# A change to a kernel

A Trainium2 kernel in Tile. Each change is traced through the code before it is run; then its result is given, and at the end why.

## The inputs

From the reference program:

~~~python
D_MODEL = 1024
BATCH = 1
SEQ = 512
DEPTH = 1
CHUNK = 64
Q_BLOCK = 128
EPS = 1e-6
D_MIX = D_MODEL
M_HEADS = 4
M_WIDTH = D_MIX // 2
M_HEAD_DIM = M_WIDTH // M_HEADS
CONV_WIDTH = 4
A_HEADS = 4
A_WIDTH = D_MIX - M_WIDTH
A_HEAD_DIM = A_WIDTH // A_HEADS
A_QK_DIM = A_HEAD_DIM // 2
IN_SIZES = (2 * M_WIDTH, M_WIDTH, M_WIDTH, M_HEADS, M_HEADS, A_WIDTH, A_WIDTH, A_WIDTH)
IN_COLS = sum(IN_SIZES)
IN_SPLITS = tuple(int(s) for s in np.cumsum(IN_SIZES)[:-1])
N_GROUPS = 4
EXPERTS_PER_GROUP = 8
N_EXPERTS = N_GROUPS * EXPERTS_PER_GROUP
TOP_K = 2
D_EXPERT = D_MODEL // 2
MOE_BLOCK = 256
PLE_DIM = 256
MIX_WIDTH = D_MODEL
POOL_WIDTH = MIX_WIDTH // 2
POOL_WINDOWS = (2, 4, 8, 16)
N_POOL_GROUPS = len(POOL_WINDOWS)
POOL_GROUP = POOL_WIDTH // N_POOL_GROUPS
HEAD_DIM = 64
ATTN_WIDTH = MIX_WIDTH - POOL_WIDTH
N_Q_HEADS = ATTN_WIDTH // HEAD_DIM
N_KV_HEADS = 2
GQA_GROUP = N_Q_HEADS // N_KV_HEADS
KV_WIDTH = N_KV_HEADS * HEAD_DIM
WINDOW = 128
BLOCK = 128
def setup_inputs(seed=0):
    out = dict(first_inputs(seed))
    for name, value in second_inputs(seed + 1).items():
        if name != "x":
            out[name + "_2"] = value
    return out
def setup_inputs(seed=0):
    import zlib
    import numpy as np
    out = dict(_drawn_inputs(seed))
    spreads = {}
    factors = {'norm1_w': 2.843,
     'b_igate': 64.0,
     'conv_b': 4.494,
     'm_norm_w': 3.349,
     'q_norm_w': 5.755,
     'k_norm_w': 4.75,
     'lambda_q1': 5.272,
     'a_norm_w': 3.881,
     'norm2_w': 3.847,
     'b_group': 6.177,
     'b_expert': 4.472,
     'attn_sinks_2': 200.0,
     'ln1_b_2': 2.889,
     'ln2_b_2': 3.154,
     'b_ple_gate_2': 8.0}
    for name, (base, spread) in spreads.items():
        noise = np.random.default_rng([zlib.crc32(name.encode()), seed]).standard_normal(out[name].shape)
        drawn = base * np.exp(spread * noise) if base else spread * noise
        out[name] = __import__('jax').numpy.asarray(drawn.astype(out[name].dtype))
    for name, factor in factors.items():
        out[name] = (out[name] * factor).astype(out[name].dtype)
    return out
~~~

## The kernel

This version passes the check below. Parts that the changes do not touch are left out, as marked.

~~~python
import math
from contextlib import ExitStack
import concourse.bass as bass
import concourse.tile as tile
from concourse import mybir
from concourse._compat import with_exitstack
F32 = mybir.dt.float32
F32R = mybir.dt.float32r
I32 = mybir.dt.int32
U32 = mybir.dt.uint32
AF = mybir.ActivationFunctionType
ALU = mybir.AluOpType
AX = mybir.AxisListType
PSUM = bass.MemoryType.PSUM
S, D = 512, 1024
NT = 4
EPS = 1e-6
BIG = 1e30
WB = 2112
N_WARM = 14
LAMBDA_INIT = 0.8 - 0.6 * math.exp(0.0)
@with_exitstack
def hybrid_moe_block(ctx: ExitStack, tc: tile.TileContext, A, out):
    nc = tc.nc
    V, P, T, G = nc.vector, nc.scalar, nc.tensor, nc.gpsimd
    def bcast(ap, n, offset=0):
        return bass.AP(tensor=ap.tensor, offset=ap.offset + offset, ap=[[0, 128], [1, n]])
    const = ctx.enter_context(tc.tile_pool(name="const", bufs=1))
    small = ctx.enter_context(tc.tile_pool(name="small", bufs=4))
    big = ctx.enter_context(tc.tile_pool(name="big", bufs=3))
# ... lines 31 to 41 stand in the diff
        return psp.tile(list(shape), F32, name=f"ps_{tag}", tag=tag, bufs=NPS[tag])
    def big_tile(shape, dt, name):
        return big.tile(shape, dt, name=name, tag="b16", bufs=3)
    def wload(parts, nk, n):
        raw = slot(cur["raw"][cur["n"] % 2])
        rv = raw[:, :nk * n].rearrange("p (k n) -> p k n", k=nk)
        o = 0
        for src, c, *ks in parts:
            if ks:
                nc.sync.dma_start(rv[:, ks[0]:ks[1]], src)
            else:
                nc.sync.dma_start(rv[:, :, o:o + c], src)
                o += c
        return rv
    def wsplit(rv, nk, n, by_head=False):
        hi = slot(cur["hi"][cur["n"] % 2], F32R)
        lo = slot(cur["lo"][cur["n"] % 2], F32R)
        cur["n"] += 1
        hv = hi[:, :nk * n].rearrange("p (k n) -> p k n", k=nk)
        lv = lo[:, :nk * n].rearrange("p (k n) -> p k n", k=nk)
        for h in range(2):
            s = slice(nk // 2 * h, nk // 2 * (h + 1))
            r_, h_, l_ = rv[:, s], hv[:, s], lv[:, s]
            if by_head:
                r_ = rv.rearrange("p k (g c d) -> p k g c d", g=2, c=2)[:, :, :, h]
                h_, l_ = [v.rearrange("p k (c g d) -> p k c g d", g=2, c=2)[:, :, h] for v in (hv, lv)]
            P.activation(h_, r_, AF.Copy)
            V.tensor_tensor(l_, r_, h_.bitcast(F32), op=ALU.subtract)
        return hv, lv
    def wblock(parts, nk=8, n=256):
        return wsplit(wload(parts, nk, n), nk, n)
# ... lines 73 to 76 left out
    def rsqrt(dst, xh, n):
        t = small.tile([128, n], I32, name=f"rsi{n}")
        V.tensor_scalar(t, xh.bitcast(I32), 1, None, op0=ALU.logical_shift_right)
        y = small.tile([128, n], F32, name=f"rsy{n}")
        V.tensor_scalar(y.bitcast(I32), t, -1.0, 1593268703.0, op0=ALU.mult, op1=ALU.add)
        a = small.tile([128, n], F32, name=f"rsa{n}")
        for it in range(3):
# ... lines 84 to 88 left out
            V.scalar_tensor_tensor(dst if it == 2 else y, a, 1.5, y, op0=ALU.subtract, op1=ALU.mult, reverse0=True)
# ... lines 90 to 95 left out
    es1 = ExitStack()
    pA = es1.enter_context(tc.tile_pool(name="pA", bufs=1))
    esx = ExitStack()
    px = esx.enter_context(tc.tile_pool(name="px", bufs=2))
    xts = []
    n1row = px.tile([128, D], F32, name="n1row", bufs=1)
# ... lines 102 to 104 left out
    for t in range(NT):
        xt = px.tile([128, D], F32, name="xt", bufs=4)
        nc.sync.dma_start(xt, x_in[:, t])
        xts.append(xt)
        if t == 1:
            nc.sync.dma_start(n1row, bcast(A["norm1_w"], D))
# ... lines 111 to 116 left out
    warm = bank("po")
    for _ in range(N_WARM):
        T.matmul(warm[:, :128], ones, ones, start=True, stop=True)
    jp = pA.tile([128, 128], I32)
    G.iota(jp, pattern=[[1, 128]], base=0, channel_multiplier=-1)
    ident = const.tile([128, 128], F32)
    V.tensor_scalar(ident, jp, 0.0, None, op0=ALU.is_equal)
    hTh = big_tile([128, 8, S], F32R, "hTh")
    hTl = big_tile([128, 8, S], F32R, "hTl")
    avt = big_tile([128, 2, NT, 512], F32, "avt")
# ... lines 127 to 131 left out
    def turn(src, t, dh, dl, nch=8, c0=0):
        for j in range(0, nch, 4):
# ... lines 134 to 137 left out
            P.activation(dh[:, c0 + j:c0 + j + 4, ts], pt, AF.Copy)
            V.tensor_tensor(dl[:, c0 + j:c0 + j + 4, ts], pt, dh.bitcast(F32)[:, c0 + j:c0 + j + 4, ts], op=ALU.subtract)
    for t in range(NT):
        xn = px.tile([128, D], F32, name="xn", bufs=4)
        ss = small.tile([128, 1], F32, name="ss")
        P.activation(xn, xts[t], AF.Square, accum_out=ss)
        rs = small.tile([128, 1], F32, name="rs")
        rsqrt(rs, half_ms(ss, D, EPS), 1)
        V.scalar_tensor_tensor(xn, xts[t], rs, n1row, op0=ALU.mult, op1=ALU.mult)
# ... lines 147 to 149 left out
    esx.close()
    wk = es1.enter_context(tc.tile_pool(name="wk", bufs=2, reuse_waits="tile"))
# ... lines 152 to 161 left out
    for nm, n in (("conv_w", 32), ("conv_b", 8), ("pool_scale_2", 4), ("norm2_w", 8)):
        a = A[nm]
        nc.sync.dma_start(vrow[r:r + n], bass.AP(tensor=a.tensor, offset=a.offset, ap=[[128, n], [1, 128]]))
        VC[nm] = r
        r += n
    for nm in ("m_norm_w", "a_norm_w"):
        a = A[nm]
        nc.sync.dma_start(vrow[r:r + 1], bass.AP(tensor=a.tensor, offset=a.offset, ap=[[128, 1], [1, 128]]))
        VC[nm] = r
        r += 1
    for nm in ("q_norm_w", "k_norm_w"):
        a = A[nm]
        nc.sync.dma_start(vrow[r:r + 1], bass.AP(tensor=a.tensor, offset=a.offset, ap=[[1, 1], [0, 2], [1, 64]]))
        VC[nm] = r
        r += 1
    cols = const.tile([128, NR], F32)
    def col(nm, i=0):
        c = VC[nm] + i
        return cols[:, c:c + 1]
    lam4 = pA.tile([128, 4, 64], F32)
    for i, nm in enumerate(("lambda_q1", "lambda_k1", "lambda_q2", "lambda_k2")):
        nc.sync.dma_start(lam4[:, i], bcast(A[nm], 64))
# ... lines 184 to 199 left out
    mv1 = slot(10)[:, :NT * 4 * 129].rearrange("p (t h d) -> p t h d", t=NT, h=4)
# ... lines 201 to 205 left out
    def qk_slab(hd, i):
        if hd not in qks:
            qks[hd] = slot(6 + hd)
        return qks[hd][:, i * S:(i + 1) * S]
    def hm_slab(chunk, i):
        pr = (chunk // 2 + 2) % 4
        if pr not in hms:
            hms[pr] = slot(6 + pr, F32R)
        j = 2 * (chunk % 2) + i
        return hms[pr][:, j * S:(j + 1) * S]
    def qk_units(c0, b, is_k, blk=None):
        blk = blk or wblock(wi(c0 + 256 * b, 256))
        qn = []
        for t in range(NT):
            ps = tok_proj(blk, t, 256)
            sq = wk.tile([128, 256], F32, name="sq")
            P.activation(sq, ps[:, :256], AF.Square)
            q = wk.tile([128, 4, 64], F32, name="qn", bufs=5)
            P.activation(q, ps[:, :256].rearrange("p (g d) -> p g d", g=4), AF.Copy)
            ss = small.tile([128, 4], F32, name="qss")
            V.tensor_reduce(ss, sq.rearrange("p (g d) -> p g d", g=4), axis=AX.X, op=ALU.add)
            ms = small.tile([128, 4], F32, name="qms")
            V.tensor_scalar(ms, ss, 0.5 / 64, 0.5 * EPS, op0=ALU.mult, op1=ALU.add)
            rs = small.tile([128, 4], F32, name="qrs")
            rsqrt(rs, ms, 4)
            G.tensor_tensor(q, q, rs[:, :, None].to_broadcast([128, 4, 64]), op=ALU.mult)
            qn.append(q)
            yield
        for h in range(2):
# ... lines 235 to 239 left out
            if is_k:
                for c in range(2):
                    o = qk_slab(hd, 1 + c)
                    cs, zs = slice(c * 64, c * 64 + 64), slice((1 - c) * 64, (1 - c) * 64 + 64)
                    G.memset(o[zs], 0.0)
                    P.activation(o[cs], ptf[cs], AF.Copy, scale=wqk[cs])
                    akT[hd, c] = o
            else:
                aqT[hd] = qk_slab(hd, 0)
                P.activation(aqT[hd], ptf, AF.Copy)
# ... lines 250 to 256 left out
    def av_dst(t, b, ps):
        P.activation(av[:, t, 256 * b:256 * b + 256], ps, AF.Copy)
    def mv_dst(t, b, ps):
        P.activation(mv1[:, t, 2 * b:2 * b + 2, :128], ps.rearrange("p (h d) -> p h d", h=2), AF.Copy)
    def mo_units(b):
        n = 256 if b == 0 else 264
        blk = wblock(wi(C_MO + 256 * b, n), n=n)
        for t in range(NT):
            ps = tok_proj(blk, t, n)
            th = wk.tile([128, 256], F32, name="sq")
            P.activation(th, ps[:, :256], AF.Tanh, scale=0.5)
# ... lines 268 to 271 left out
    def diff_units(h):
        po = bank("po", (128, NT, 128))
        r0s = small.tile([128, NT], F32, name="r0s")
        for t in range(NT):
            L = (t + 1) * 128
            ts = slice(t * 128, t * 128 + 128)
            nm = small.tile([128, 2], F32, name="nm")
            sm = small.tile([128, 2], F32, name="sm")
            p = []
            for c in range(2):
# ... lines 282 to 286 left out
                V.tensor_reduce(nm[:, c:c + 1], sc[:, :L], axis=AX.X, op=ALU.max, negate=True)
                pc = wk.tile([128, S], F32, name=f"p{c}")
                P.activation(pc[:, :L], sc[:, :L], AF.Exp, bias=nm[:, c:c + 1], accum_out=sm[:, c:c + 1])
                p.append(pc)
# ... lines 291 to 301 left out
            P.activation(aT[:, :t + 1], pt[:, :t + 1], AF.Copy)
            for j in range(t + 1):
                T.matmul(po[:, t], aT[:, j], av[:, j, h * 128:(h + 1) * 128], start=j == 0, stop=j == t)
        norm_turn(po, r0s, anc, EPS, 4 + h)
        yield
    def norm_turn(o, f, wcol, eps, chunk):
        ss = small.tile([128, NT], F32, name="qss")
        for t in range(NT):
            sq = wk.tile([128, 128], F32, name="nsq", bufs=1)
            P.activation(sq, o[:, t], AF.Square, scale=f[:, t:t + 1] if f is not None else 1.0, accum_out=ss[:, t:t + 1])
        ms = small.tile([128, NT], F32, name="qms")
        V.tensor_scalar(ms, ss, 0.5 / 128, 0.5 * eps, op0=ALU.mult, op1=ALU.add)
        rs = small.tile([128, NT], F32, name="qrs")
        rsqrt(rs, ms, NT)
        if f is not None:
            V.tensor_tensor(rs, rs, f, op=ALU.mult)
        pt = bank("pt", (128, 4, 128))
        on = wk.tile([128, NT, 128], F32, name="on", bufs=1)
        for t in range(NT):
            P.activation(on[:, t], o[:, t], AF.Copy, scale=rs[:, t:t + 1])
# ... lines 322 to 325 left out
        P.activation(hmTh[chunk], ptf, AF.Copy, scale=wcol)
        V.scalar_tensor_tensor(hmTl[chunk], ptf, wcol, hmTh[chunk].bitcast(F32), op0=ALU.mult, op1=ALU.subtract)
# ... lines 328 to 330 left out
    def gates():
# ... lines 332 to 335 left out
        P.activation(gt[:, 1], gt[:, 0], AF.Exp, scale=-1.0)
        P.activation(gt[:, 2], gt[:, 1], AF.Ln, bias=1.0)
        V.tensor_scalar(gt[:, 3], gf, 0.0, None, op0=ALU.min)
        V.tensor_tensor(gt[:, 3], gt[:, 3], gt[:, 2], op=ALU.subtract)
# ... lines 340 to 344 left out
        V.tensor_tensor(gcol, gi, pF, op=ALU.subtract)
# ... lines 346 to 360 left out
        P.activation(em, gt[:, 5], AF.Exp, scale=-1.0)
    mqk = {}
    def mlstm_proj_units(h):
        blk = wblock([(w_in[:, :, h * 128:(h + 1) * 128], 128), (w_in[:, :, 512 + h * 128:512 + (h + 1) * 128], 128)])
        for i in range(2):
# ... lines 366 to 368 left out
            P.activation(y, ps, AF.Identity, bias=col("conv_b", ch), scale=col("conv_w", 3 * 8 + ch))
# ... lines 370 to 374 left out
            P.activation(th, y, AF.Tanh, scale=0.5)
# ... lines 376 to 378 left out
    def mlstm_units(h):
# ... lines 380 to 386 left out
        for j in range(NT):
            n = S - 128 * j
            d = wk.tile([128, n], F32, name=f"D{j}", bufs=1)
# ... lines 390 to 395 left out
            PT.append(d)
# ... lines 397 to 402 left out
            da = small.tile([128, 1], F32, name="da")
            V.tensor_scalar(da, pn[:, 128:129], -1.0, em[:, t, h:h + 1], op0=ALU.mult, op1=ALU.max)
            V.tensor_scalar(da, pn[:, 128:129], da, None, op0=ALU.max)
            rd = small.tile([128, 1], F32, name="rd")
            V.reciprocal(rd, da)
            V.scalar_tensor_tensor(o[:, t], pn[:, :128], rd, tsg[:, t, h * 128:(h + 1) * 128],
                                   op0=ALU.mult, op1=ALU.mult)
            if t % 2:
                yield
        norm_turn(o, None, col("m_norm_w"), 4 * EPS, h)
        yield
    aq0 = qk_units(C_AQ, 0, False, blk0)
    next(aq0)
    pc0 = bank("pt")
    T.transpose(pc0[:, :r], vrow[:r], ident[:r, :r])
    V.tensor_copy(cols[:, :r], pc0[:, :r])
    wqk = const.tile([128, 1], F32)
    V.scalar_tensor_tensor(wqk, col("q_norm_w"), 0.125, col("k_norm_w"), op0=ALU.mult, op1=ALU.mult)
    for _ in range(3):
        next(aq0)
    ak0 = qk_units(C_AK, 0, True, wsplit(raw1, 8, 256))
    next(ak0), next(ak0), next(ak0)
    for _ in aq0:
        pass
    next(ak0)
    av0 = copy_units(C_AV, 0, av_dst)
    next(av0), next(av0), next(av0)
    for _ in ak0:
        pass
    for _ in av0:
# ... lines 433 to 439 stand in the diff
    lx = small.tile([128, 2], F32, name="lx")
    P.activation(lx, le, AF.Exp)
    V.scalar_tensor_tensor(neglam, lx[:, 1:2], LAMBDA_INIT, lx[:, 0:1], op0=ALU.subtract, op1=ALU.subtract)
    anc = const.tile([128, 1], F32)
    V.tensor_scalar(anc, col("a_norm_w"), 1.0 - LAMBDA_INIT, None, op0=ALU.mult)
    run_all(diff_units(0), qk_units(C_AQ, 1, False))
    run_all(diff_units(1), qk_units(C_AK, 1, True))
    run_all(copy_units(C_AV, 1, av_dst))
    run_all(diff_units(2), mo_units(1))
    gates()
    run_all(diff_units(3), mo_units(0))
    run_all(copy_units(C_MV, 0, mv_dst))
    run_all(copy_units(C_MV, 1, mv_dst))
    run_all(mlstm_proj_units(0))
    run_all(mlstm_units(0), mlstm_proj_units(1))
    run_all(mlstm_units(1), mlstm_proj_units(2))
    w_out = A["w_out"].rearrange("o (k p) n -> p (o k) n", p=128)
    x1 = big_tile([128, NT, D], F32, "x1")
    def wo_tile(w, ws, ks, t, c0, n):
        ps = bank("mm")
        ts = slice(t * 128, (t + 1) * 128)
        mm3(ps[:, :n], [hmTh[k][:, ts] for k in ks], [hmTl[k][:, ts] for k in ks],
            [w[0][:, i, ws:ws + n] for i in range(len(ks))], [w[1][:, i, ws:ws + n] for i in range(len(ks))])
        xs = x1[:, t, c0:c0 + n]
        V.tensor_tensor(xs, ps[:, :n], xs, op=ALU.add)
    def woA_units():
        for b in range(4):
            w = wblock([(w_out[:, 4:8, 256 * b:256 * b + 256], 256, 0, 4), (w_out[:, 0:2, 256 * b:256 * b + 256], 256, 4, 6)],
                       nk=6, n=256)
            for t in range(NT):
                wo_tile(w, 0, (4, 5, 6, 7, 0, 1), t, 256 * b, 256)
                yield
    run_all(mlstm_units(2), mlstm_proj_units(3))
    G.dma_start(x1, x_in)
    run_all(mlstm_units(3), woA_units())
    woB = wblock([(w_out[:, 2:4], D)], nk=2, n=D)
    es1.close()
    wg_d = A["w_gate"].rearrange("o e (k p) n -> (o e) p k n", p=128)
    wu_d = A["w_up"].rearrange("o e (k p) n -> (o e) p k n", p=128)
    wd_d = A["w_down"].rearrange("o e (k p) n -> (o e) p k n", p=128)
    chunk_src = []
    for pr in range(16):
        for src in (wg_d, wu_d):
            for kh in range(2):
                for e in (2 * pr, 2 * pr + 1):
                    chunk_src.append(src[e, :, 4 * kh:4 * kh + 4, :])
        for nh in range(2):
            for e in (2 * pr, 2 * pr + 1):
# ... lines 488 to 500 stand in the diff
            c = slot(held[-1])[:, :2048].rearrange("p (k n) -> p k n", k=4)
            nc.sync.dma_start(c, chunk_src[len(chunks)])
# ... lines 503 to 514 stand in the diff
    G.dma_start(pin, A["p_2"].rearrange("a b (t p) c -> p (a b t) c", p=128))
    praw = prt.tile([128, 2, D], F32, name="praw")
# ... lines 517 to 530 stand in the diff
    e8 = prt.tile([128, NT, 8], F32, name="e8")
    ef = prt.tile([128, NT, 2], F32, name="ef")
    oh = prt.tile([128, NT, 2, 32], F32, name="oh_e")
    tot = prt.tile([128, NT, 32], F32, name="tot")
# ... lines 535 to 542 stand in the diff
        V.scalar_tensor_tensor(o, io256[:, :n], sl[:, t, 1:2], o.bitcast(F32), op0=ALU.is_equal, op1=ALU.add)
    def group_hot():
        return prt.tile([128, NT, 256], F32R, name="ohp", bufs=1)
    rss, pls = {}, {}
    def route_a(t):
# ... lines 548 to 556 stand in the diff
                T.transpose(pt[:, c], xr[:, (4 * j + c) * 128:(4 * j + c + 1) * 128], ident)
            P.activation(hT[:, 4 * j:4 * j + 4], pt, AF.Copy)
        ss = small.tile([128, 1], F32, name="ss")
        V.tensor_tensor(ss, s2[:, 0:1], s2[:, 1:2], op=ALU.add)
        rs = small.tile([128, 1], F32, name="rs")
        rsqrt(rs, half_ms(ss, D, EPS), 1)
        pl = bank("sc", (128, 36))
        for k in range(8):
            T.matmul(pl, hT[:, k], wr[:, k], start=k == 0, stop=k == 7)
        rss[t], pls[t] = rs, pl
    def route_b(t):
        rs, pl = rss[t], pls[t]
        V.scalar_tensor_tensor(lg[:, t, 0:4], pl[:, 0:4], rs, rb[:, 0:4], op0=ALU.mult, op1=ALU.add)
        V.scalar_tensor_tensor(lg[:, t, 8:40], pl[:, 4:36], rs, rb[:, 4:36], op0=ALU.mult, op1=ALU.add)
        V.max(g8[:, t], lg[:, t, 0:8])
        gix = small.tile([128, 8], U32, name="gix")
        V.max_index(gix, g8[:, t], lg[:, t, 0:8])
        gf_ = small.tile([128, 1], F32, name="gixf")
        V.tensor_copy(gf_, gix[:, 0:1])
        el = small.tile([128, 32], F32, name="el", bufs=2)
        V.tensor_scalar(el, iog, gf_, -BIG, op0=ALU.not_equal, op1=ALU.mult)
        V.tensor_tensor(el, el, lg[:, t, 8:40], op=ALU.add)
        V.max(e8[:, t], el)
        eix = small.tile([128, 8], U32, name="eix")
        V.max_index(eix, e8[:, t], el)
        V.tensor_copy(ef[:, t], eix[:, 0:2])
        V.tensor_tensor(oh[:, t], io256[:, None, :32].to_broadcast([128, 2, 32]),
                        ef[:, t, :, None].to_broadcast([128, 2, 32]), op=ALU.is_equal)
        V.tensor_tensor(tot[:, t], oh[:, t, 0], oh[:, t, 1], op=ALU.add)
# ... lines 586 to 592 stand in the diff
        V.tensor_scalar(far, rk[:, t], 64.0, -65536.0, op0=ALU.is_ge, op1=ALU.mult)
        near = small.tile([128, 2], F32, name="near")
        V.scalar_tensor_tensor(near, ef[:, t], 64.0, rk[:, t], op0=ALU.mult, op1=ALU.add)
        V.tensor_tensor(slotn[:, t], near, far, op=ALU.add)
        one_hot(hot0, slotn, t, 256)
    def route_c(t):
# ... lines 599 to 605 stand in the diff
            for j in (0, 512):
# ... lines 607 to 612 stand in the diff
        wo_tile(woB, 512, (2, 3), t, 512, 512)
        route_a(t)
        if t:
            route_b(t - 1)
# ... lines 617 to 625 stand in the diff
            V.tensor_tensor(xT[:, j:j + nb, :n], ps, w.to_broadcast([128, nb, n]), op=ALU.mult)
# ... lines 627 to 634 stand in the diff
            for i, hh in enumerate((h2h, h2l)):
                T.matmul(ps[:, c], hh[:, t, ds_], oh_[:, t, :n],
                         start=i == 0 and t == 0 and (c == 0 or not by_tile), stop=i == 1 and t == NT - 1,
                         skip_group_check=by_tile)
        if by_tile:
            pss = [bank(b, (128, nb, n)) for b in ("mm", "mm", "mm", "po")]
            for t in range(NT):
                for j in range(4):
                    for c in range(nb):
                        part(pss[j], nb * j, c, t)
            for j in range(4):
                evict_x(xT, nb * j, pss[j], nb, n)
            return xT
        for j in range(0, 8, nb):
            ps = bank("pt", (128, nb, n))
            for c in range(nb):
                for t in range(NT):
                    part(ps, j, c, t)
            evict_x(xT, j, ps, nb, n)
        return xT
    def turn_hot(oh_, c0, n):
# ... lines 656 to 662 stand in the diff
    def ple_units():
        cap[0] = len(chunk_src)
        lent.extend(free.pop(0) for _ in range(4))
        wv = slot(lent[0], F32R)[:, :4 * S].rearrange("p (i k n) -> p i k n", i=2, k=2)
        pT = slot(lent[1], F32R)[:, :4 * S].rearrange("p (i k s) -> p i k s", i=2, k=2)
        for k in range(2):
            pt = bank("pt", (128, 4, 128))
            for t in range(NT):
                T.transpose(pt[:, t], pin[:, t, k * 128:(k + 1) * 128], ident)
            ptf = pt.rearrange("p a b -> p (a b)")
            P.activation(pT[:, 0, k], ptf, AF.Copy)
            V.tensor_tensor(pT[:, 1, k], ptf, pT.bitcast(F32)[:, 0, k], op=ALU.subtract)
        for h in range(2):
            hs = slice(512 * h, 512 * h + 512)
            P.activation(wv[:, 0], praw[:, :, hs], AF.Copy)
            V.tensor_tensor(wv[:, 1], praw[:, :, hs], wv.bitcast(F32)[:, 0], op=ALU.subtract)
            i = lent[2 + h]
            pres.append((i, slot(i)[:, :4 * S].rearrange("p (t n) -> p t n", t=NT)))
            yield
            for t in range(NT):
                ts = slice(t * 128, (t + 1) * 128)
                ps = bank("mm")
                mm3(ps, [pT[:, 0, k, ts] for k in range(2)], [pT[:, 1, k, ts] for k in range(2)],
                    [wv[:, 0, k] for k in range(2)], [wv[:, 1, k] for k in range(2)])
                P.activation(pres[h][1][:, t], ps, AF.Copy, scale=0.5)
                yield
    fill = [iter(()), 0]
    def fill_in():
        if fill[1]:
            fill[1] -= 1
            next(fill[0])
    def expert_rows(xT, c0, n, hot, wsrc):
        ne = n // 64
        gu = []
        for m in range(2):
            ps = bank("mm")
            for kh in range(2):
                for k in range(4):
                    for e in range(ne):
                        T.matmul(ps[64 * e:64 * e + 64], xT[:, 4 * kh + k, c0 + 64 * e:c0 + 64 * e + 64],
                                 wsrc(m, kh, e, k),
                                 start=kh == 0 and k == 0, stop=kh == 1 and k == 3, skip_group_check=True)
# ... lines 705 to 717 stand in the diff
            for k in range(4):
# ... lines 719 to 726 stand in the diff
                pc = bank("sc")
                T.matmul(pc, oT[:n, t], yh[:n], start=True, stop=False)
                T.matmul(pc, oT[:n, t], yl[:n], start=False, stop=True)
# ... lines 730 to 736 stand in the diff
        P.activation(gw[:, t, 4:8], lg[:, t, 0:4], AF.Exp, bias=gw[:, t, 0:1], accum_out=gw[:, t, 1:2])
    V.tensor_tensor(gw[:, :, 2:3], e8[:, :, 1:2], e8[:, :, 0:1], op=ALU.subtract)
    P.activation(gw[:, :, 2:3], gw[:, :, 2:3], AF.Exp)
# ... lines 740 to 746 stand in the diff
    V.tensor_copy(wds[:, :, :, 0], wd[:, :, 0])
    V.tensor_tensor(wds[:, :, :, 1], wd[:, :, 0], wds.bitcast(F32)[:, :, :, 0], op=ALU.subtract)
    def slot_weights(oh_, c0, pr):
        pw = bank("po", (128, 4))
        for t in range(NT):
            T.matmul(pw, oh_[:, t, c0:c0 + 128], wds[:, t, 2 * pr:2 * pr + 2].rearrange("p e i -> p (e i)"),
                     start=t == 0, stop=t == NT - 1)
        ws = mp.tile([128, 1], F32, name="ws", bufs=3)
        for e in range(2):
            V.tensor_reduce(ws[64 * e:64 * e + 64], pw[64 * e:64 * e + 64, 2 * e:2 * e + 2], axis=AX.X, op=ALU.add)
        return ws
    def overflow():
        pcn = bank("po", (128, 32))
        for t in range(NT):
            T.matmul(pcn, ones, tot[:, t], start=t == 0, stop=t == NT - 1)
        novi = prt.tile([128, 32], I32, name="novi")
        V.tensor_scalar(novi, pcn, 1.0, -1.0, op0=ALU.max, op1=ALU.add)
        V.tensor_scalar(novi, novi, 6, None, op0=ALU.logical_shift_right)
        nov = prt.tile([128, 32], F32, name="nov")
        V.tensor_copy(nov, novi)
        oincl = prt.tile([128, 32], F32, name="oincl")
        V.tensor_tensor_scan(oincl, nov, nov, 0.0, op0=ALU.add, op1=ALU.bypass)
        obase = prt.tile([128, 32], F32, name="obase")
        V.tensor_tensor(obase, oincl, nov, op=ALU.subtract)
        novt = prt.tile([1, 1], I32, name="novt")
        V.tensor_copy(novt, oincl[0:1, 31:32])
        n_over = nc.values_load(novt[0:1, 0:1], min_val=0, max_val=15)
        with tc.If(n_over > 0):
            rki = prt.tile([128, NT, 2], I32, name="rki")
            V.tensor_copy(rki, rk)
            rqi = prt.tile([128, 2, NT, 2], I32, name="rqi")
            V.tensor_scalar(rqi[:, 0], rki, 6, None, op0=ALU.logical_shift_right)
            V.tensor_scalar(rqi[:, 1], rki, 63, None, op0=ALU.bitwise_and)
            rq = prt.tile([128, 2, NT, 2], F32, name="rq")
# ... lines 781 to 787 stand in the diff
                q0 = small.tile([128, 2], F32, name="q0")
                V.tensor_scalar(q0, rq[:, 0, t], 0.0, 65536.0, op0=ALU.is_equal, op1=ALU.mult)
                V.tensor_tensor(b0, b0, rq[:, 0, t], op=ALU.add)
# ... lines 791 to 797 stand in the diff
            V.tensor_reduce(oe, ce, axis=AX.X, op=ALU.add)
            oei = prt.tile([1, 16], I32, name="oei")
            V.tensor_scalar(oei, oe, 31.0, None, op0=ALU.min)
            oetab = tc.dram_tile([16, 1], I32, name="oetab")
            with nc.allow_non_contiguous_dma(reason="a small table"):
                nc.sync.dma_start(oetab.rearrange("b o -> o b"), oei)
            with tc.For_i(0, n_over, 1) as i:
                ei = prt.tile([1, 1], I32, name="lei")
                nc.sync.dma_start(ei, oetab[bass.ds(i, 1)])
                ev = nc.sync.value_load(ei[0:1, 0:1], min_val=0, max_val=31)
                oh_ = group_hot()
                pw = bank("po", (128, 2))
# ... lines 810 to 825 stand in the diff
                expert_rows(xT, 0, 64, lambda: (oT, ws), wsrc)
                V.tensor_scalar(osl, osl, -64.0, None, op0=ALU.add)
    for g in range(8):
        if g:
            oh_ = group_hot()
            sl = small.tile([128, NT, 2], F32, name="slp")
# ... lines 832 to 838 stand in the diff
            pr = 2 * g + i
            if pr == P_PLE:
                load_chunks(12 * pr)
                fill[:] = [ple_units(), 6]
                fill_in()
            def wsrc(m, half, e, k):
                c = 12 * pr + 4 * m + 2 * half
                if e == 0 and k == 0:
                    load_chunks(c)
                return chunks[c + e][:, k]
            def hot():
                return turn_hot(oh_, 128 * i, 128), slot_weights(oh_, 128 * i, pr)
            expert_rows(xT, 128 * i, 128, hot, wsrc)
        if g == 0:
            overflow()
    es3.close()
    es_rt.close()
    ple = tc.dram_tile([2, S, 512], F32, name="ple")
    FR = [i for i in free + held if i < NSLOT] + lent
    cur.update(raw=(FR[0], FR[1]), hi=(FR[2], FR[3]), lo=(FR[4], FR[5]), n=0)
    w_in2 = A["w_in_2"].rearrange("o (k p) n -> p (o k) n", p=128)
    def wi2(*spans):
        return wblock([(w_in2[:, :, a:b], b - a) for a, b in spans])
    kv = wi2((1024, 1280))
    h_h = big_tile([128, 8, S], F32R, "h_h")
    h_l = big_tile([128, 8, S], F32R, "h_l")
    def tok3(w, t, ncol, c0=0):
        hi, lo = w
        ps = bank("mm")
        ts = slice(t * 128, (t + 1) * 128)
        mm3(ps[:, :ncol], [h_h[:, k, ts] for k in range(8)], [h_l[:, k, ts] for k in range(8)],
# ... lines 870 to 877 left out
    def quad(i):
        return slot(i, F32R)[:, :4 * S].rearrange("p (c s) -> p c s", c=4)
    yTh = quad(FR[7]), quad(FR[9])
    yTl = quad(FR[8]), quad(FR[10])
    es6 = ExitStack()
    pa = es6.enter_context(tc.tile_pool(name="pa", bufs=2, reuse_waits="tile"))
# ... lines 884 to 888 left out
    for i in range(3):
        G.memset(pads[i][:, :16], 0.0)
    G.memset(kT[0][64:], 0.0)
    G.memset(kT[1][:64], 0.0)
    def swa_units(c, qT):
# ... lines 894 to 908 left out
        nm = small.tile([128, NT, 2], F32, name="wnm")
        V.tensor_scalar(nm, mx, -1.0, None, op0=ALU.mult)
        es_ = small.tile([128, NT, 2], F32, name="wes")
        V.tensor_tensor(es_, nm, sk, op=ALU.add)
        P.activation(es_, es_, AF.Exp)
        sm = small.tile([128, NT, 2], F32, name="wsm")
        po = bank("po", (128, NT, 2, 64))
        for n in range(NT):
# ... lines 917 to 920 left out
            for g in range(2):
                P.activation(sc[:, n, g, j0:], sc[:, n, g, j0:], AF.Exp, bias=nm[:, n, g:g + 1],
# ... lines 923 to 927 left out
            else:
                P.activation(eT[:, :, 2 - nj:], pt[:, :, 2 - nj:], AF.Copy)
            for g in range(2):
                for j in range(2 - nj, 2):
                    T.matmul(po[:, n, g], eT[:, g, j], vv[:, n - 1 + j, g * 64:(g + 1) * 64],
# ... lines 933 to 938 left out
        for n in range(NT):
            V.tensor_tensor(ya[:, n].rearrange("p (g c d) -> p g c d", g=2, c=4)[:, :, c], po[:, n],
                            rr[:, n, :, None].to_broadcast([128, 2, 64]), op=ALU.mult)
        yield
    def pool_group(g, ps):
        w = 2 ** (g + 1)
        P.activation(pads[0][:, 16:], ps, AF.Copy)
# ... lines 946 to 953 left out
        V.scalar_tensor_tensor(dT, sT, 1.0 / w, pads[0][:, 16:], op0=ALU.mult, op1=ALU.subtract)
        yield
        po = bank("mm")
        T.matmul(po, wp[:, g], dT, start=True, stop=True)
        P.activation(yTh[0][:, g], po, AF.Copy, scale=col("pool_scale_2", g))
        V.scalar_tensor_tensor(yTl[0][:, g], po, col("pool_scale_2", g), yTh[0].bitcast(F32)[:, g],
                               op0=ALU.mult, op1=ALU.subtract)
    qTs = {}
    def q_units(b):
        q0 = 512 + 128 * b
        w = wsplit(wload([(w_in2[:, :, q0 + 256 * g:q0 + 256 * g + 128], 128) for g in range(2)], 8, 256), 8, 256, True)
        for c in range(2):
            ps = feat3(w, 128 * c)
            qT = pa.tile([128, S], F32, name="qT")
            P.activation(qT, ps, AF.Copy)
# ... lines 969 to 976 left out
    for t in range(NT):
# ... lines 978 to 980 left out
        P.activation(kk[:, t], ps[:, :128], AF.Copy)
# ... lines 982 to 985 left out
    P.activation(kT[0][:64], ptf[:64], AF.Copy)
    P.activation(kT[1][64:], ptf[64:], AF.Copy)
# ... lines 988 to 992 left out
    ndi = scr.bitcast(I32)[:, 0, 0]
    G.iota(ndi, pattern=[[1, 256]], base=-128, channel_multiplier=-1)
# ... lines 995 to 999 left out
    bias = slot(FR[6])[:, :2048].rearrange("p (c g j) -> p c g j", c=4, g=2)
# ... lines 1001 to 1007 left out
    cnt = pa.tile([128, 16], I32, name="cnt", bufs=1)
    G.iota(cnt, pattern=[[1, 16]], base=1, channel_multiplier=0)
# ... lines 1010 to 1041 left out
    es6.close()
    es7 = ExitStack()
    pv = es7.enter_context(tc.tile_pool(name="pv", bufs=2, reuse_waits="tile"))
    def row(nm):
        t = pv.tile([128, D], F32, name="row")
        nc.scalar.dma_start(t, bcast(A[nm], D))
        return t
    acc = const.tile([128, NT, 4], F32, name="acc")
    def layer_norm(t, gr, br, n):
        aj = small.tile([128, 4], F32, name="aj")
        nmu = small.tile([128, 1], F32, name="nmu")
        V.tensor_scalar(aj[:, :n], acc[:, t, :n], -1.0 / D, 0.0, op0=ALU.mult, op1=ALU.add, accum_out=nmu)
        ss = small.tile([128, 1], F32, name="ss")
        sq = pv.tile([128, D], F32, name="lnsq", bufs=1)
        P.activation(sq, x1[:, t], AF.Square, bias=nmu, accum_out=ss)
        V.scalar_tensor_tensor(x1[:, t], x1[:, t], nmu, gr, op0=ALU.add, op1=ALU.mult)
        rs = small.tile([128, 1], F32, name="rs")
        rsqrt(rs, half_ms(ss, D, 1e-5), 1)
        V.scalar_tensor_tensor(x1[:, t], x1[:, t], rs, br, op0=ALU.mult, op1=ALU.add)
# ... lines 1061 to 1069 left out
    es7.close()
    es7 = ExitStack()
    pf = es7.enter_context(tc.tile_pool(name="pf", bufs=2, reuse_waits="tile"))
    pv = pf
    for hf in range(2):
# ... lines 1075 to 1077 left out
        def ff1_out(i, ps):
# ... lines 1079 to 1081 left out
            P.activation(fh[i], r, AF.Copy)
            V.tensor_tensor(fl[i], r, fh[i].bitcast(F32), op=ALU.subtract)
# ... lines 1084 to 1132 left out
    es7.close()
    es8 = ExitStack()
    pv = es8.enter_context(tc.tile_pool(name="pz", bufs=2, reuse_waits="tile"))
# ... lines 1136 to 1144 left out
    for b, t in order:
# ... lines 1146 to 1151 left out
        P.activation(z, z, AF.Tanh, scale=0.5)
# ... lines 1153 to 1155 left out
    es8.close()
# ... lines 1157 to 1161 left out
def kernel(**inputs):
# ... lines 1163 to 1171 left out
    out = nc.dram_tensor("out_0_dram", (1, S, D), F32, kind="ExternalOutput").ap()
# ... lines 1173 to 1176 left out
~~~

## The check

Each version is built for the chip and then run in the instruction-level simulator with its race detector on. The run must end, and the outputs must be finite and agree with the reference within bounds. A version can fail by a data race, a semaphore race, a deadlock, NaN or inf, wrong values, a read of memory that it has not written, or a refusal by the build. The simulator fills memory that was never written with NaN and refuses most reads of bytes that still belong to an earlier tile. Tile gives a tile its slot at its first write; tiles of one tag take their slots in the order in which the code first writes them, while other ready work may be reordered; a deadlock over slots is found when the kernel is built.

## Change 1, to the kernel above

~~~diff
--- before.py
+++ after.py
@@ -31,11 +31,13 @@
     psp = ctx.enter_context(tc.tile_pool(name="psp", bufs=2, space=PSUM))
     slots = ctx.enter_context(tc.tile_pool(name="slots", bufs=1, side="right"))
     NSLOT = 11
-    RO = (10, 0, 1, 11, 12, 2, 4, 3, 5, 6, 7, 8, 9)
+    RO = (10, 0, 1, 13, 14, 11, 12, 2, 4, 3, 5, 6, 7, 8, 9)
     def slot(i, dt=F32):
+        if i >= 13:
+            return mp.tile([128, 2048], dt, name=f"slot{i}", tag="zz" if i == 13 else "yy", bufs=1)
         if i >= NSLOT:
             return prt.tile([128, 2048], dt, name=f"slot{i}", tag=f"s{i}", bufs=1)
-        return slots.tile([128, WB], dt, name=f"slot{i}", tag=f"s{i}")
+        return slots.tile([128, 2048 if 6 <= i < 10 else WB], dt, name=f"slot{i}", tag=f"s{i}")
     cur = {"raw": (0, 1), "hi": (2, 3), "lo": (4, 5), "n": 0}
     NPS = {"mm": 3, "sc": 2, "pt": 2, "po": 1}
     def bank(tag, shape=(128, 512)):
@@ -433,7 +435,7 @@
         pass
     neglam = const.tile([128, 1], F32)
     le = small.tile([128, 2], F32, name="le")
-    lj = small.tile([128, 64], F32, name="lj", tag="oj", bufs=2)
+    lj = small.tile([128, 64], F32, name="lj", tag="oj", bufs=1)
     for i in range(2):
         V.scalar_tensor_tensor(lj, lam4[:, 2 * i], 1.0, lam4[:, 2 * i + 1], op0=ALU.mult, op1=ALU.mult,
                                accum_out=le[:, i:i + 1])
@@ -488,13 +490,15 @@
                 chunk_src.append(wd_d[e, :, :, 512 * nh:512 * nh + 512])
     chunks = []
     P_PLE = 10
-    cap = [12 * P_PLE + len(RO) - 4]
+    cap = [12 * P_PLE + len(RO) - 2 - 4]
     free = list(RO)
     held = []
     ring_used = [0]
     def load_chunks(at):
         while ring_used[0] < at:
-            free.append(held.pop(0))
+            i = held.pop(0)
+            if i < 13:
+                free.append(i)
             ring_used[0] += 1
         while free and len(chunks) < min(cap[0], len(chunk_src)):
             held.append(free.pop(0))
@@ -503,12 +507,16 @@
             chunks.append(c)
     es_rt = ExitStack()
     prt = es_rt.enter_context(tc.tile_pool(name="prt", bufs=1, reuse_waits="tile"))
-    es2 = ExitStack()
-    pR = es2.enter_context(tc.tile_pool(name="pR", bufs=2, reuse_waits="tile"))
-    wr = pR.tile([128, 8, 36], F32, name="wr", bufs=1)
+    es3 = ExitStack()
+    mp = es3.enter_context(tc.tile_pool(name="mp", bufs=2, reuse_waits="tile"))
+    h2l = big_tile([128, NT, D], F32R, "h2l")
+    h2h = big_tile([128, NT, D], F32R, "h2h")
+    def x_tile():
+        return mp.tile([128, 2048], F32, name="xT", tag="xT", bufs=1)
+    wr = prt.tile([128, 8, 36], F32, name="wr")
     G.dma_start(wr[:, :, 0:4], A["w_group"].rearrange("o (k p) n -> p (o k) n", p=128))
     G.dma_start(wr[:, :, 4:36], A["w_expert"].rearrange("o (k p) n -> p (o k) n", p=128))
-    rb = pR.tile([128, 36], F32, name="rb", bufs=1)
+    rb = prt.tile([128, 36], F32, name="rb")
     G.dma_start(rb[:, 0:4], bcast(A["b_group"], 4))
     G.dma_start(rb[:, 4:36], bcast(A["b_expert"], 32))
     pin = prt.tile([128, NT, 256], F32, name="pin")
@@ -517,14 +525,15 @@
     G.dma_start(praw, A["w_ple_2"].rearrange("o (k p) n -> p (o k) n", p=128))
     for k in range(8):
         V.tensor_scalar(wr[:, k], wr[:, k], col("norm2_w", k), None, op0=ALU.mult)
-    ioti = pR.tile([128, 256], I32, name="ioti", bufs=1)
+    xi = x_tile().bitcast(I32)
+    ioti = xi[:, :256]
     G.iota(ioti, pattern=[[1, 256]], base=0, channel_multiplier=0)
     io256 = prt.tile([128, 256], F32, name="io256")
     G.tensor_copy(io256, ioti)
-    iogi = pR.tile([128, 4, 8], I32, name="iogi", bufs=1)
-    G.iota(iogi, pattern=[[1, 4], [0, 8]], base=0, channel_multiplier=0)
+    iogi = xi[:, 256:288]
+    G.iota(iogi.rearrange("p (a b) -> p a b", a=4), pattern=[[1, 4], [0, 8]], base=0, channel_multiplier=0)
     iog = prt.tile([128, 32], F32, name="iog")
-    G.tensor_copy(iog, iogi.rearrange("p a b -> p (a b)"))
+    G.tensor_copy(iog, iogi)
     lg = prt.tile([128, NT, 40], F32, name="lg")
     G.memset(lg, -3.0e38)
     g8 = prt.tile([128, NT, 8], F32, name="g8")
@@ -535,8 +544,6 @@
     rk = prt.tile([128, NT, 2], F32, name="rk")
     slotn = prt.tile([128, NT, 2], F32, name="slotn")
     wt = prt.tile([128, NT, 2], F32, name="wt")
-    h2h = big_tile([128, NT, D], F32R, "h2h")
-    h2l = big_tile([128, NT, D], F32R, "h2l")
     def one_hot(oh_, sl, t, n):
         o = oh_[:, t, :n]
         V.tensor_scalar(o, io256[:, :n], sl[:, t, 0:1], None, op0=ALU.is_equal)
@@ -548,9 +555,8 @@
         xr = x1[:, t]
         s2 = small.tile([128, 2], F32, name="s2")
         for j in range(2):
-            sq = pR.tile([128, 512], F32, name="sq2")
+            sq = h2h[:, t, 512 * j:512 * j + 512]
             P.activation(sq, xr[:, 512 * j:512 * j + 512], AF.Square, accum_out=s2[:, j:j + 1])
-        hT = pR.tile([128, 8, 128], F32, name="h2T")
         for j in range(2):
             pt = bank("pt", (128, 4, 128))
             for c in range(4):
@@ -586,7 +592,7 @@
         pc = bank("sc", (128, 32))
         for j in range(t + 1):
             T.matmul(pc, tri_strict if j == t else ones, tot[:, j], start=j == 0, stop=j == t)
-        oj = small.tile([128, 2, 32], F32, name="oj", bufs=2)
+        oj = small.tile([128, 2, 32], F32, name="oj", bufs=1)
         V.tensor_tensor(oj, oh[:, t], pc[:, None, :].to_broadcast([128, 2, 32]), op=ALU.mult)
         V.tensor_reduce(rk[:, t], oj, axis=AX.X, op=ALU.add)
         far = small.tile([128, 2], F32, name="far")
@@ -599,7 +605,6 @@
         xr, rs = x1[:, t], rss[t]
         P.activation(h2h[:, t], xr, AF.Copy, scale=rs)
         if t < NT - 1:
-            h2 = pR.tile([128, D], F32, name="h2", bufs=1)
             P.activation(h2, xr, AF.Copy, scale=rs)
             G.tensor_tensor(h2l[:, t], h2, h2h.bitcast(F32)[:, t], op=ALU.subtract)
         else:
@@ -607,6 +612,8 @@
                 V.scalar_tensor_tensor(h2l[:, t, j:j + 512], xr[:, j:j + 512], rs, h2h.bitcast(F32)[:, t, j:j + 512],
                                        op0=ALU.mult, op1=ALU.subtract)
     hot0 = group_hot()
+    xb = x_tile()
+    hT, h2 = xb[:, :1024].rearrange("p (k s) -> p k s", k=8), xb[:, 1024:]
     load_chunks(0)
     for t in range(NT):
         wo_tile(woB, 0, (2, 3), t, 0, 512)
@@ -617,9 +624,6 @@
             route_c(t - 1)
     route_b(NT - 1)
     route_c(NT - 1)
-    es2.close()
-    es3 = ExitStack()
-    mp = es3.enter_context(tc.tile_pool(name="mp", bufs=2, reuse_waits="tile"))
     def evict_x(xT, j, ps, nb, n):
         if (j // nb) % 2:
             w = cols[:, VC["norm2_w"] + j:VC["norm2_w"] + j + nb, None]
@@ -627,8 +631,8 @@
         else:
             for c in range(nb):
                 P.activation(xT[:, j + c, :n], ps[:, c], AF.Copy, scale=col("norm2_w", j + c))
-    def dispatch(oh_, n, by_tile=False):
-        xT = mp.tile([128, 8, 256], F32, name="xT", bufs=1)
+    def dispatch(xt, oh_, n, by_tile=False):
+        xT = xt[:, :8 * n].rearrange("p (k n) -> p k n", k=8)
         nb = 512 // n
         def part(ps, j, c, t):
             ds_ = slice((j + c) * 128, (j + c) * 128 + 128)
@@ -656,7 +660,7 @@
         pt = bank("pt", (128, NT, 128))
         for t in range(NT):
             T.transpose(pt[:n, t], oh_.bitcast(F32)[:, t, c0:c0 + n], ident)
-        oT = mp.tile([128, NT, 128], F32R, name="oT", bufs=2)
+        oT = yy[:, 3].rearrange("p (t n) -> p t n", t=NT)
         P.activation(oT[:n], pt[:n], AF.Copy)
         return oT
     pres, lent = [], []
@@ -705,13 +709,13 @@
             gu.append(ps)
             fill_in()
         oT, ws = hot()
-        sl = mp.tile([128, 512], F32, name="sl", bufs=1)
+        sl = zz[:, :512]
         P.activation(sl[:n], gu[0][:n], AF.Silu)
         V.tensor_tensor(sl[:n], sl[:n], gu[1][:n], op=ALU.mult)
         pt = bank("pt", (128, 4, 128))
         for c in range(4):
             T.transpose(pt[:, c, :n], sl[:n, c * 128:(c + 1) * 128], ident[:n, :n])
-        hT = mp.tile([128, 4, 128], F32, name="hT", bufs=1)
+        hT = zz[:, 512:1024].rearrange("p (c n) -> p c n", c=4)
         P.activation(hT[:, :, :n], pt[:, :, :n], AF.Copy)
         for nh in range(2):
             ps = bank("mm")
@@ -719,8 +723,7 @@
                 for e in range(ne):
                     T.matmul(ps[64 * e:64 * e + 64], hT[:, k, 64 * e:64 * e + 64], wsrc(2, nh, e, k),
                              start=k == 0, stop=k == 3, skip_group_check=True)
-            yh = mp.tile([128, 512], F32R, name="yh", bufs=2)
-            yl = mp.tile([128, 512], F32R, name="yl", bufs=2)
+            yh, yl = yy[:, alt("y")], yy[:, 2]
             P.activation(yh[:n], ps[:n], AF.Copy, scale=ws[:n])
             V.scalar_tensor_tensor(yl[:n], ps[:n], ws[:n], yh.bitcast(F32)[:n], op0=ALU.mult, op1=ALU.subtract)
             for t in range(NT):
@@ -730,7 +733,13 @@
                 xs = x1[:, t, 512 * nh:512 * nh + 512]
                 V.tensor_tensor(xs, pc, xs, op=ALU.add)
             fill_in()
-    xT = dispatch(hot0, 256, by_tile=True)
+    xT = dispatch(x_tile(), hot0, 256, by_tile=True)
+    zz = mp.tile([128, 2048], F32, name="zz", tag="zz", bufs=1)
+    yy = mp.tile([128, 4, 512], F32R, name="yy", tag="yy", bufs=1)
+    turns = {"y": 0, "lw": 0}
+    def alt(nm):
+        turns[nm] ^= 1
+        return turns[nm]
     gw = prt.tile([128, NT, 8], F32, name="gw")
     for t in range(NT):
         V.tensor_scalar(gw[:, t, 0:1], g8[:, t, 0:1], -1.0, None, op0=ALU.mult)
@@ -740,7 +749,7 @@
     V.scalar_tensor_tensor(gw[:, :, 3:4], gw[:, :, 2:3], 1.0, gw[:, :, 1:2], op0=ALU.add, op1=ALU.mult)
     V.reciprocal(wt[:, :, 0:1], gw[:, :, 3:4])
     V.tensor_tensor(wt[:, :, 1:2], wt[:, :, 0:1], gw[:, :, 2:3], op=ALU.mult)
-    wd = mp.tile([128, NT, 2, 32], F32, name="wd", tag="sl", bufs=1)
+    wd = zz[:, 512:768].rearrange("p (t c e) -> p t c e", t=NT, c=2)
     V.tensor_tensor(wd, oh, wt[:, :, :, None].to_broadcast([128, NT, 2, 32]), op=ALU.mult)
     V.tensor_tensor(wd[:, :, 0], wd[:, :, 0], wd[:, :, 1], op=ALU.add)
     wds = prt.tile([128, NT, 32, 2], F32R, name="wds")
@@ -781,7 +790,7 @@
             V.tensor_copy(rq, rqi)
             osl = prt.tile([128, NT, 2], F32, name="osl")
             for t in range(NT):
-                oj = small.tile([128, 2, 32], F32, name="oj", bufs=2)
+                oj = small.tile([128, 2, 32], F32, name="oj", bufs=1)
                 V.tensor_tensor(oj, oh[:, t], obase[:, None, :].to_broadcast([128, 2, 32]), op=ALU.mult)
                 b0 = small.tile([128, 2], F32, name="ob0")
                 V.tensor_reduce(b0, oj, axis=AX.X, op=ALU.add)
@@ -791,7 +800,7 @@
                 V.tensor_scalar(b0, b0, -1.0, 64.0, op0=ALU.add, op1=ALU.mult)
                 V.tensor_tensor(b0, b0, rq[:, 1, t], op=ALU.add)
                 V.tensor_tensor(osl[:, t], b0, q0, op=ALU.subtract)
-            ce = mp.tile([1, 16, 32], F32, name="oce", tag="sl", bufs=1)
+            ce = zz[0:1, :512].rearrange("p (b e) -> p b e", b=16)
             V.tensor_tensor(ce, io256[0:1, :16, None].to_broadcast([1, 16, 32]),
                             oincl[0:1, None, :].to_broadcast([1, 16, 32]), op=ALU.is_ge)
             oe = prt.tile([1, 16], F32, name="oe")
@@ -810,16 +819,18 @@
                 for t in range(NT):
                     one_hot(oh_, osl, t, 64)
                     for c in range(2):
-                        o = small.tile([128, 64], F32, name="o1", tag="oj", bufs=2)
+                        o = small.tile([128, 64], F32, name="o1", tag="oj", bufs=1)
                         V.tensor_scalar(o, io256[:, :64], osl[:, t, c:c + 1], None, op0=ALU.is_equal)
                         T.matmul(pw[:64, 0:1], o, wt[:, t, c:c + 1], start=t == 0 and c == 0,
                                  stop=t == NT - 1 and c == 1)
                 ws = mp.tile([128, 1], F32, name="ws", bufs=3)
                 V.tensor_copy(ws[:64], pw[:64, 0:1])
-                xT = dispatch(oh_, 64)
+                xb = x_tile()
+                xT = dispatch(xb, oh_, 64)
                 oT = turn_hot(oh_, 0, 64)
                 def wsrc(m, half, e, k):
-                    w = mp.tile([128, 512], F32, name="lw", tag="yl", bufs=2)
+                    i = alt("lw")
+                    w = xb[:, 512 + 512 * i:1024 + 512 * i]
                     src = (wg_d, wu_d, wd_d)[m][bass.ds(ev, 1)].rearrange("e p k n -> p (e k) n")
                     nc.sync.dma_start(w, src[:, 4 * half + k] if m < 2 else src[:, k, 512 * half:512 * half + 512])
                     return w
@@ -832,7 +843,7 @@
             V.tensor_scalar(sl, slotn, -256.0 * g, None, op0=ALU.add)
             for t in range(NT):
                 one_hot(oh_, sl, t, 256)
-            xT = dispatch(oh_, 256)
+            xT = dispatch(x_tile(), oh_, 256)
         else:
             oh_ = hot0
         for i in range(2):
~~~

### Trace

1. Hunks in order.
- `RO` gains ids 13, 14. `slot` sends these to `mp` tags `zz`, `yy`, and slots 6 to 9 narrow from 2112 to 2048 columns.
- `lj`, `oj`, `o1`: tag `oj` goes from `bufs=2` to 1.
- `cap` subtracts 2; `load_chunks` drops ids 13 and 14 on release.
- `mp` opens early and `pR` vanishes; `wr`, `rb` move to `prt`; `h2l`, `h2h` are created earlier; `x_tile` (tag `xT`, one buffer) is added.
- `ioti`, `iogi` become views of an x tile; `sq` becomes a slice of `h2h`; `hT`, `h2` become halves of `xb`.
- `dispatch` takes its tile as an argument; `oT`, `yh`, `yl` become slices of `yy`; `sl`, `hT`, `wd`, `ce` slices of `zz`; `lw` a slice of `xb`.

2. Narrow slots. Does any user of slots 6 to 9 exceed 2048 columns? `qk_slab` reaches index 2, so 1536; `hm_slab` has j at most 3, so 2048. The 264-wide block (8*264 = 2112) goes through `wblock` on slots 0 to 5. `mv1` needs 4*4*129 = 2064 and sits in slot 10, still `WB`. Before `es_rt` closes, every printed use fits; the later mapping is step 5.

3. Tag `oj` with one buffer. In `route_b` the chain is write `oj`, then reduce. In the overflow loop `o` is written by Vector and read by a matmul before the next `o`. No two tiles of the tag are needed together, so one buffer only serialises.

4. Ring arithmetic. `load_chunks(0)`: 15 free ids, limit 129, so chunks 0 to 14 load; chunk 3 is in id 13 and chunk 4 in id 14. `load_chunks(2)` frees 10 and 0, loading 15 and 16. `load_chunks(4)` frees 1 and drops 13, loading 17. `load_chunks(6)` drops 14 and frees 11, loading 18. `load_chunks(8)` frees 12 and 2. From there 13 ids cycle and at least c+13 chunks are loaded for every c until the cap, so `chunks[c + e]` exists. At pair 10, `load_chunks(120)` leaves chunks 120 to 128 held (9) and 4 free, which the four `free.pop(0)` calls need. `cap` = 120+15-2-4 = 129 agrees.

5. Which ids are lent? Chunk k of 15 or more uses entry (k-15) mod 13 of (10,0,1,11,12,2,4,3,5,6,7,8,9). For 129, 114 mod 13 = 10, giving 7, and then 8, 9, 10. None is 11 or 12, so none dies with `prt`. The nine still circulating are 0,1,11,12,2,4,3,5,6, and 192-129 = 63 is a multiple of 9, so the final order is the same. `FR` = 0,1,2,4,3,5,6,7,8,9,10. Raw, hi and lo land on 0 to 5, all wide; `FR[6]` = 6 holds `bias`, 2048; the quads take 7 to 10 at 4*512 = 2048. Every narrow slot gets a 2048 user in the printed lines.

6. Tag `zz`, one buffer: id 13's chunk 3, then tile `zz`. The first write of `zz` is `V.tensor_tensor(wd, oh, ...)`, which stands in the code before the matmuls reading chunk 3. Is that a cycle? The release needs chunk 3's reads in `wsrc(0, 1, 1, k)`. Those need `xT` (evicted before `wd`), the chunk DMA and an `mm` bank; the three `mm` banks of `dispatch` are released by `evict_x`. None needs `wd`, `wds` or anything in `zz`: `hot()` is called only after both m passes. So `wd` waits while TensorE runs, the held-back Vector and Scalar work being its own dependents. Everything is before the `tc.If` in `overflow`, so the release is not shut behind a block boundary. No cycle follows, only delay.

7. Tag `yy`: chunk 4 in id 14 is read in m = 1, half 0, e = 0. The first `yy` write is `oT` inside `hot()`, after both `gu` banks were filled in code. Banks: `gu` takes two of three `mm`, `turn_hot` a `pt`, `slot_weights` the `po` that `dispatch` evicted. The `pt` holder waits for gate matmuls that want no `pt`. This closes as well.

8. Tag `xT`: the iota tile, then `xb`, then the dispatch tiles. The iota tile's readers are the two `G.tensor_copy` calls. `xb` is first written by the `hT` copy in `route_a(0)`; `hT` (columns 0 to 1023) and `h2` (1024 to 2047) are disjoint. Reuse by t+1 is write-after-read inside one tile, which Tile tracks. `iogi` is 32 wide and its 4x8 view matches the iota pattern.

9. Names. `route_a` and `route_c` lost their local `hT`, `h2` and read the enclosing pair, assigned before the loop over t. `expert_rows` keeps its own `hT`. `overflow` has a local `xb`, which its `wsrc` uses. `zz`, `yy`, `alt` are defined before the first `expert_rows`, and `mp` before `load_chunks(0)`.

10. `h2h` as scratch. `route_a(t)` writes squares to `h2h[:, t]`, keeping only `s2`; `route_c(t)` overwrites all 1024 columns before the dispatch matmuls. The tile is F32R under both writers. Slots of `b16`: `x1` holds one and two come from `hTh`, `hTl`, `avt`, whose readers are all earlier. Both fit.

11. Overflow overlaps. With n = 64, `xT` is columns 0 to 511; `lw` takes 512:1024 or 1024:1536. `sl` is 0:512 of `zz`, `hT` 512:1024, `wd` 512:768 consumed by `wds` first. `yh` alternates rows 0 and 1, `yl` is row 2, `oT` row 3. With n = 64 the reads `oT[:n]`, `hT[:, k, 0:64]`, `yl[:n]` cover written parts only. Back-edge ordering is the loop's barrier.

12. Space. Old `mp`: 8192 + 4096 + 2048 + 2048 + 4096 + 4096 = 24576 plus `ws`; new: 3*8192 = 24576 plus `ws`, equal. `prt` gains 1152 + 144 (160 padded); slots give back 4*64*4 = 1024 and `oj` 256. The net is 16 to 32 bytes per partition. The printed pools reach about 205.6 thousand bytes before `const` and `small`, against roughly 213 thousand usable. Those two pools are partly in left-out lines, so the total cannot be formed; the near-exact balance leaves this as the chief uncertainty.

13. Weighing. No race, cycle or stale read survives. The riskiest new access is `wd` into `zz` while chunk 3 holds that slot; the gate matmuls not depending on `hot()` close it. A build refusal for space is the remaining danger, worth some tens of bytes. The forecast is a pass.

Verdict before the run: it passes the check (chance of passing: 77 in 100).

### Result

The version passed the check.

## Why change 1 passed

A near version was refused by the build:

~~~text
ValueError: I-3843 (InstTensorTensor): ins[0], tensor 'ps_po_3841', is in PSUM, which the Pool engine (nc.gpsimd) cannot read or write, and the compiler refuses it. Issue this instruction on nc.vector or nc.scalar, or give it a tensor in SBUF
  line 1189, in kernel: hybrid_moe_block(tc, aps, out)
  line 626, in hybrid_moe_block: route_c(t - 1)
  line 612, in route_c: G.tensor_tensor(h2l[:, t, j:j + 512], h2, h2h.bitcast(F32)[:, t, j:j + 512], op=ALU.subtract)
~~~

From that version to this one (the hunks that bear on the fault; 8 others are left out):

~~~diff
--- before.py
+++ after.py
@@ -558,5 +558,4 @@
             sq = h2h[:, t, 512 * j:512 * j + 512]
             P.activation(sq, xr[:, 512 * j:512 * j + 512], AF.Square, accum_out=s2[:, j:j + 1])
-        hT = hTs[:, t % 2]
         for j in range(2):
             pt = bank("pt", (128, 4, 128))
@@ -607,8 +606,6 @@
         P.activation(h2h[:, t], xr, AF.Copy, scale=rs)
         if t < NT - 1:
-            for j in (0, 512):
-                h2 = bank("po")
-                P.activation(h2, xr[:, j:j + 512], AF.Copy, scale=rs)
-                G.tensor_tensor(h2l[:, t, j:j + 512], h2, h2h.bitcast(F32)[:, t, j:j + 512], op=ALU.subtract)
+            P.activation(h2, xr, AF.Copy, scale=rs)
+            G.tensor_tensor(h2l[:, t], h2, h2h.bitcast(F32)[:, t], op=ALU.subtract)
         else:
             for j in (0, 512):
@@ -616,5 +613,6 @@
                                        op0=ALU.mult, op1=ALU.subtract)
     hot0 = group_hot()
-    hTs = x_tile().rearrange("p (i k s) -> p i k s", i=2, k=8)
+    xb = x_tile()
+    hT, h2 = xb[:, :1024].rearrange("p (k s) -> p k s", k=8), xb[:, 1024:]
     load_chunks(0)
     for t in range(NT):
~~~

The easiest place to break was the home of `h2` once `pR` was gone. `G.tensor_tensor(h2l[:, t], h2, h2h.bitcast(F32)[:, t], op=ALU.subtract)` runs on Pool, so its operands must lie in SBUF. The line that keeps this right is `hT, h2 = xb[:, :1024].rearrange("p (k s) -> p k s", k=8), xb[:, 1024:]`: `xb` comes from `x_tile()` in `mp`, an SBUF pool, and `h2` is its upper 1024 columns, disjoint from `hT`.

The near version spent the whole x tile on a double-buffered `hTs`, so `h2` had no room there and became `h2 = bank("po")`, a PSUM tile. The build stopped at `ins[0], tensor 'ps_po_3841', is in PSUM`, in `route_c`. The rule comes from the message, and the Trainium skill's PSUM page agrees that GpSimd has no PSUM access. Giving up the second `hT` (`hT = hTs[:, t % 2]`) freed those columns.

The shared `zz` and `yy` slots also hold. Tile `wd` waits for chunk 3's reads, and those matmuls come before `hot()` and read neither `zz` nor `yy`.

The trace in hindsight. The forecast was right. No step's conclusion is false, but step 7 misnames the matmuls that the `pt` holder waits for: chunk 4 comes from `wu_d`, so its readers are the m = 1 up matmuls, not gate matmuls. Steps 6 and 7 closed the slot-sharing danger, and step 8 put `h2` in columns 1024 to 2047 of `xb`. What went unsaid is the engine: no step tested the `G.tensor_tensor` that reads `h2` for PSUM, which is where the near version failed. The recount agrees: `cap` 129, lent ids 7, 8, 9, 10, a net 16 to 32 bytes, and 205568 bytes for the printed pools. Step 12 rested on left-out `const` and `small` lines; the pass settles that the space sufficed in the build. How the chip orders these reuses is not run.

To carry over. When a change moves a scratch tile to another pool to save space, check each engine that reads or writes it against the new memory: a tile touched by an `nc.gpsimd` instruction must stay out of PSUM.
